# A change to a kernel

A Trainium2 kernel in raw Bass. Each change is traced through the code before it is run; then its result is given, and at the end why.

## The inputs

From the reference program:

~~~python
D_MODEL = 1024
BATCH = 1
SEQ = 512
DEPTH = 1
DEC_BATCH = 8
DEC_SEQ = 8
PAST_LEN = 1024
PAGE_SIZE = 128
POOL_WIDTH = D_MODEL // 2
POOL_WINDOWS = (2, 4, 8, 16)
POOL_GROUPS = len(POOL_WINDOWS)
POOL_GROUP_WIDTH = POOL_WIDTH // POOL_GROUPS
POOL_STATE = max(POOL_WINDOWS) - 1
HEAD_DIM = 64
N_HEADS = (D_MODEL - POOL_WIDTH) // HEAD_DIM
N_KV = 2
REP = N_HEADS // N_KV
NSA_WIDTH = N_HEADS * HEAD_DIM
KV_WIDTH = N_KV * HEAD_DIM
L_CMP = 32
STRIDE = 16
L_SEL = 64
TOP_N = 16
WINDOW = 512
N_BUCKETS = 32
MAX_DIST = 128
D_FF = ((8 * D_MODEL // 3 + 127) // 128) * 128
IN_WIDTH = POOL_WIDTH + NSA_WIDTH + 6 * KV_WIDTH + 3 * N_HEADS
ALPHA = (2.0 * DEPTH) ** 0.25
BETA = (8.0 * DEPTH) ** -0.25
Q_BLOCK = 64
LN_EPS = 1e-5
NEG = -1e30
kernel_name = "hymba_pool_nsa_macaron_decode_step"
~~~

The reference program's inputs, by name, type and shape:

~~~text
x_prompt: float32 [1, 512, 1024]
x_sample: float32 [8, 8, 1024]
c_prompt: float32 [1, 1024]
c_sample: float32 [8, 1024]
cache_k_cmp: float32 [1, 80, 128, 2, 64]
cache_v_cmp: float32 [1, 80, 128, 2, 64]
cache_k_slc: float32 [1, 80, 128, 2, 64]
cache_v_slc: float32 [1, 80, 128, 2, 64]
page_table: int32 [8, 8]
state_k_win: float32 [1, 8, 512, 2, 64]
state_v_win: float32 [1, 8, 512, 2, 64]
state_pool: float32 [1, 8, 15, 512]
w_ada: float32 [1, 1024, 9216]
b_ada: float32 [1, 9216]
ln_gain: float32 [1, 3, 1024]
ln_bias: float32 [1, 3, 1024]
w_ffn1_in: float32 [1, 1024, 5632]
w_ffn1_out: float32 [1, 2816, 1024]
w_ffn2_in: float32 [1, 1024, 5632]
w_ffn2_out: float32 [1, 2816, 1024]
w_in: float32 [1, 1024, 1816]
w_phi_k1: float32 [1, 2048, 64]
w_phi_k2: float32 [1, 64, 64]
w_phi_v1: float32 [1, 2048, 64]
w_phi_v2: float32 [1, 64, 64]
cmp_pos: float32 [1, 32, 64]
w_pool: float32 [1, 4, 128, 128]
pool_scale: float32 [1, 512]
w_out: float32 [1, 1024, 1024]
rel_bias: float32 [8, 32]
~~~

## The kernel

This version passes the check below. Parts that the changes do not touch are left out, as marked.

~~~python
from contextlib import ExitStack
import numpy as np
import concourse.bass as bass
from concourse import mybir
F32 = mybir.dt.float32
F32R = mybir.dt.float32r
I32 = mybir.dt.int32
ALU = mybir.AluOpType
ACT = mybir.ActivationFunctionType
AX = mybir.AxisListType
P = 128
D = 1024
KT = D // P
TP = 512
NB = 8
NI = 8
TS = NB * NI
# ... lines 18 to 23 stand in the diff
PAST, PAGE = 1024, 128
NPG = PAST // PAGE
WIN = 512
LC, STR = 32, 16
CP = (TP - LC) // STR + 1
# ... lines 29 to 33 left out
ALPHA = 2.0 ** 0.25
# ... lines 35 to 38 left out
QSC = -(DH ** -0.5)
EOFF = 128
BTW = EOFF + PAST + NI
# ... lines 42 to 50 stand in the diff
    CH0[_n], SL0[_n] = _c, tuple(_s)
    _c, _s = _c + _k, [_s[0] + _a, _s[1] + _b]
NCHUNK = _c
PV_BADA, PV_G, PV_B, PV_PS = 0, 72, 96, 120
PV_N = 124
SHIFT = (0, 24, 48)
SCALE = (8, 32, 56)
GATE = (16, 40, 64)
ACOL = 256
ADA_PRE, ADA_IN, ADA_OUT = 8, FT, 36 - 8 - FT
# ... lines 61 to 66 left out
def build(nc, x_prompt, x_sample, c_prompt, c_sample, cache_k_cmp, cache_v_cmp, cache_k_slc, cache_v_slc,
# ... lines 68 to 73 left out
    with ExitStack() as ctx:
        def sb(name, shape, dt=F32, where=ctx):
            return where.enter_context(nc.sbuf_tensor(name, shape, dt))
        def sem(name):
            return ctx.enter_context(nc.semaphore(name))
        XT = sb("XT", [P, KT, T])
        RAW = sb("RAW", [P, 2, WCH])
        WH = sb("WH", [P, 2, WCH], F32R)
        WL = sb("WL", [P, 2, WCH], F32R)
        AW = sb("AW", [P, 2, WCH])
        ADA = sb("ADA", [P, 72, NC])
        PV = sb("PV", [P, PV_N])
        CT = sb("CT", [P, KT, 32])
        SEL = sb("SEL", [P, NC])
        IDN = sb("IDN", [P, P])
        ONE = sb("ONE", [P, P])
        EPSC = sb("EPSC", [P, 1])
        IX = sb("IX", [1, NB * NPG], I32)
        T2 = sb("T2", [P, 2, T])
        RSUM = sb("RSUM", [P, P])
        COV = sb("COV", [P, NBLK])
        JV = sb("JV", [P, NBLK - 3])
# ... lines 96 to 101 stand in the diff
        HH = sb("HH", [P, FT, T], F32R, over)
        HL = sb("HL", [P, FT, T], F32R, over)
        over.close()
        AR2N, AR1N = 2 * KT * T, 2 * FT * T
        AR2 = sb("AR2", [P, AR2N])
        AR1 = sb("AR1", [P, AR1N])
# ... lines 108 to 120 left out
        ps = ctx.enter_context(nc.psum_tensor("ps", [P, 8, 512], F32))
# ... lines 122 to 126 left out
        chunk_mm = sem("chunk_mm")
        slot_free = [sem("slot_free0"), sem("slot_free1")]
# ... lines 129 to 143 left out
        ct_ready = sem("ct_ready")
        pv_t = sem("pv_t")
        x_t = sem("x_t")
# ... lines 147 to 159 stand in the diff
        us_ready = sem("us_ready")
# ... lines 161 to 170 stand in the diff
            return ap.rearrange("p (h t) -> p h t", h=2)
        def tile_at(tensor, m):
            return tensor[:, ds(m, 1), :].rearrange("p a (h t) -> p (a h) t", h=2)
        def load_chunk(sp, n, slot, parts):
            sp.wait_ge(split_done, n + 1)
            for dst, src in parts:
                sp.dma_start(dst, src).then_inc(raw_full[slot], 16)
# ... lines 178 to 191 left out
        def lo(dve, n, slot):
            dve.wait_ge(hi_done, n + 1)
            nc.vector.tensor_tensor(WL[:, slot, :], RAW[:, slot, :], WH[:, slot, :].bitcast(F32),
                                    ALU.subtract).then_inc(split_done, 1)
        def first_pair(pe, ph, made):
            pe.wait_ge(split_done, CH0[ph] + 1 + 3)
            for s in range(2):
                pe.wait_ge(slot_free[s], SL0[ph][s] + 1)
            for k in range(KT):
                pe.wait_ge(u_split, made + k + 1)
                for s in range(2):
                    w = (CH0[ph] + s) % 2
                    for q, (W, R) in enumerate(((WH, UH), (WH, UL), (WL, UH))):
                        for h in range(2):
                            mm = nc.tensor.matmul(ps[:, 2 * s + h, 0:HT], W[:, w, k * P:(k + 1) * P],
                                                  R[:, k, h * HT:(h + 1) * HT], start=(k == 0 and q == 0),
# ... lines 208 to 216 stand in the diff
                    for h in range(2):
                        mm = nc.tensor.matmul(ps[:, 2 * uslot + h, 0:HT], W[:, wslot, k * P:(k + 1) * P],
                                              R[:, k0 + k, h * HT:(h + 1) * HT],
                                              start=(first and k == 0 and q == 0),
                                              stop=(last and k == nk - 1 and q == 2))
            mm.then_inc(chunk_mm, 1)
        def next_chunk(ph, j):
            names = [q[0] for q in PHASES if q[1]]
            sizes = {q[0]: q[1] for q in PHASES}
            if j + 1 < sizes[ph]:
                return ph, j + 1
            i = names.index(ph) + 1
            return (names[i], 0) if i < len(names) else None
        def split_args(ph, j, it=None, per=0):
            n = CH0[ph] + j
            slot = n % 2
            k = (j - (slot - CH0[ph]) % 2) // 2
            full = landed(ph, slot, k)
            if it is not None:
                n = n + it * per
                full = full + it * (16 * DMAS[ph] * (per // 2))
            return n, slot, full
        AFTER = ("ffn1_in", "w_in", "ffn2_in")
        UCNT = (0, 1, 3)
        def mod_dve(m, i):
            buf = T2[:, m % 2, :]
# ... lines 243 to 252 left out
            nc.vector.tensor_tensor(us, us, sh, ALU.add).then_inc(u32_ready, 1)
        def mod_lo(dve, m, i):
            dve.wait_ge(uh_done, KT * UCNT[i] + m + 1)
            nc.vector.tensor_tensor(UL[:, m, :], T2[:, m % 2, :], UH[:, m, :].bitcast(F32),
                                    ALU.subtract).then_inc(u_split, 1)
# ... lines 258 to 329 stand in the diff
                xs = XT[:, m, TP:T].rearrange("p (b t) -> p b t", b=NB)
                us = T2[:, m % 2, TP:T].rearrange("p (b t) -> p b t", b=NB)
                sc = ADA[:, SCALE[mod] + m, 1:NC].unsqueeze(2).to_broadcast([P, NB, NI])
                sh = ADA[:, SHIFT[mod] + m, 1:NC].unsqueeze(2).to_broadcast([P, NB, NI])
# ... lines 334 to 342 stand in the diff
            buf = T2[:, 0, :]
            nc.vector.tensor_tensor(buf[:, 0:HT].unsqueeze(1), ps[:, 2 * s:2 * s + 1, 0:HT],
                                    g[:, :, 0:1].to_broadcast([P, 1, HT]), ALU.mult)
            nc.vector.tensor_tensor(buf[:, HT:TP].unsqueeze(1), ps[:, 2 * s + 1:2 * s + 2, 0:TP - HT],
                                    g[:, :, 0:1].to_broadcast([P, 1, TP - HT]), ALU.mult)
            nc.vector.tensor_tensor(buf[:, TP:T].rearrange("p (b t) -> p b t", b=NB),
                                    ps[:, 2 * s + 1, TP - HT:HT].rearrange("p (b t) -> p b t", b=NB),
                                    g[:, 0, 1:NC].unsqueeze(2).to_broadcast([P, NB, NI]),
                                    ALU.mult).then_inc(slot_free[s], 1)
            nc.vector.drain()
            nc.vector.scalar_tensor_tensor(out=XT[:, ds(m, 1), :], in0=XT[:, ds(m, 1), :], scalar=ALPHA,
                                           in1=buf.unsqueeze(1), op0=ALU.mult, op1=ALU.add)
            nc.vector.drain()
            nc.vector.tensor_tensor(RS[:, :].unsqueeze(1), RS[:, :].unsqueeze(1), XT[:, ds(m, 1), :], ALU.add)
        def ffn_pe(pe, i):
# ... lines 358 to 376 left out
            pe.wait_ge(hl_done, FT * i + 1)
            def out_body(it, ada):
                for s in range(2):
                    pe.wait_ge(slot_free[s], SL0[b][s] + 1 + it)
                    k0 = 0
                    n = it * 2 + (s + ADA_PRE + ADA_IN)
                    for c, nk in enumerate(OUTK):
                        j = 3 * s + c
                        product(pe, CH0[b] + it * 6 + j, (CH0[b] + j) % 2, s, k0, nk, HH, HL, c == 0, c == 2)
                        k0 += nk
                        if ada and c < 2:
# ... lines 388 to 398 stand in the diff
                in_act(act, i, a, 0, j, split_args(a, j + 1) if j else None)
            with act.Fori(1, FT // 2 - 1) as it:
                for j in range(4):
                    in_act(act, i, a, it, j, split_args(a, j + 1, it, 4))
# ... lines 403 to 407 left out
            with act.Fori(0, KT // 2 - 1) as it:
                for j in range(6):
                    hi(act, *split_args(b, j + 1, it, 6))
                    if i == 1 and j % 3 == 1:
                        ada_copy(act, it * 2 + (j // 3 + ADA_PRE + ADA_IN), j // 3, 1)
            for j in range(6):
# ... lines 414 to 419 stand in the diff
            if i == 1 and j == 2:
                ada_copy(act, it * 2 + ADA_PRE, 0, 1)
            f = it * 2 + j // 2
            if j % 2 == 0:
                act.wait_ge(chunk_mm, CH0[a] + it * 4 + (j + 3))
                nc.scalar.activation(tok2(MU[:, :]), psv(0), ACT.Silu).then_inc(slot_free[0], 1)
            else:
                act.wait_ge(slot_free[1], SL0[a][1] + 2 + it * 2 + j // 2)
                nc.scalar.activation(HH[:, ds(f, 1), :], T2[:, 0, :].unsqueeze(1), ACT.Copy).then_inc(hh_done, 1)
# ... lines 429 to 442 left out
        def ffn_dve(dve, i):
# ... lines 444 to 457 left out
            if i == 2:
                dve.wait_ge(ln_out, 2 * KT)
            def out_body(it, nxts):
                for s in range(2):
                    for c in range(3):
                        nx = nxts(3 * s + c)
                        if nx:
                            lo(dve, nx[0], nx[1])
                    residual(dve, it * 2 + s, s, 0 if i == 1 else 2, CH0[b] + it * 6 + (3 * s + 2 + 3))
# ... lines 467 to 478 stand in the diff
            w2v = w2[0].rearrange("(k p) n -> p k n", p=P)
            with sp.Fori(0, FT // 2) as it:
                for j in range(4):
                    slot = (CH0[a] + j) % 2
                    col = (it * 2 + j // 2) * P + (j % 2) * FF
# ... lines 484 to 487 left out
            def out_body(it, ada):
                for j in range(6):
                    slot = (CH0[b] + j) % 2
                    c = j % 3
                    k0, nk = sum(OUTK[:c]), OUTK[c]
                    load_chunk(sp, CH0[b] + it * 6 + j, slot,
                               [(RAW[:, slot, 0:nk * P].rearrange("p (k n) -> p k n", k=nk),
                                 w2v[:, k0:k0 + nk, ds((it * 2 + j // 3) * P, P)])])
                    if ada and j % 3 < 2:
                        ada_load(sp, it * 2 + (j // 3 + ADA_PRE + ADA_IN), j % 3)
# ... lines 498 to 507 left out
        def ada_part(pe, n, odd, half, pre=None):
            if half == 0:
                pe.wait_ge(ada_s, n + 1)
            if pre is None:
                pe.wait_ge(ada_full[half], (n - ADA_PRE) * 16 + 16)
                src = AW[:, half, :]
            else:
                pe.wait_ge(apre_full[n], 16)
                src = pre[:, half * 4 * ACOL:(half + 1) * 4 * ACOL]
# ... lines 517 to 553 left out
        def ada_evac_out(dve):
            dve.wait_ge(ada_sum, 2 + ADA_PRE + 1 + ADA_IN + ADA_OUT)
            ada_evac(2 * (ADA_PRE + ADA_IN), 5, 0, 2 * ADA_OUT)
            nc.vector.tensor_scalar(ADA[:, SCALE[2]:SCALE[2] + 8, :], ADA[:, SCALE[2]:SCALE[2] + 8, :], 1.0, None, ALU.add)
            nc.vector.tensor_scalar(ADA[:, GATE[2]:GATE[2] + 8, :], ADA[:, GATE[2]:GATE[2] + 8, :], 0.5, None, ALU.mult)
            nc.vector.drain()
            ada_fold(2)
# ... lines 561 to 565 left out
        QT = v1["QT"].rearrange("p (m t) -> p m t", m=15)
        NAT = v1["NAT"].rearrange("p (t n) -> p t n", t=5)
        NATP = v1["PX"][:, 0:1024].rearrange("p (t n) -> p t n", t=2)
        MKC, MVC, MKS, MVS, MKW, MVW, MG = 8, 9, 10, 11, 12, 13, 14
# ... lines 570 to 573 left out
        def win_parts(slot, c0, c1):
            wv = w_in[0].rearrange("(k p) n -> p k n", p=P)
            dst = RAW[:, slot, :].rearrange("p (k n) -> p k n", k=KT)
            return [(dst[:, :, 0:64], wv[:, :, c0]), (dst[:, :, 64:128], wv[:, :, c1])]
        NATG = []
# ... lines 579 to 583 left out
        def attn_sp(sp):
# ... lines 585 to 611 left out
            dst = RAW[:, slot, :].rearrange("p (k n) -> p k n", k=KT)
# ... lines 613 to 616 left out
            def out_load(q, j):
                slot = (n0 + j) % 2
                cols = ds((q + j) * P, P)
                dst = RAW[:, slot, :].rearrange("p (k n) -> p k n", k=KT)
# ... lines 621 to 666 left out
        def attn_pool(pool):
# ... lines 668 to 704 left out
            A_, B_ = PX[:, 0:528], PX[:, 528:1056]
            C_ = PX[:, 1056:1240].rearrange("p (b t) -> p b t", b=NB)
            D_ = PX[:, 1240:1424].rearrange("p (b t) -> p b t", b=NB)
# ... lines 708 to 713 left out
            for g, w in enumerate(POOLW):
# ... lines 715 to 718 left out
                cur, nxt, cs_, ns_ = A_, B_, C_, D_
# ... lines 720 to 766 left out
        def nat_pe(pe, k0, k1):
            for k in range(k0, k1):
                t, tiles, dst = NATG[k]
# ... lines 770 to 775 left out
        def nat_act(act, k0, k1):
            for k in range(k0, k1, 2):
                t, tiles, dst = NATG[k]
# ... lines 779 to 781 left out
        def nat_dve(dve, k0, k1):
            for k in range(k0 + 1, k1, 2):
                t, tiles, dst = NATG[k]
# ... lines 785 to 787 left out
        def attn_pe(pe):
# ... lines 789 to 909 left out
            def turn_keys(it):
                pe.wait_ge(ksn_full, it * 256 + 256)
                pe.wait_ge(kwn_full, it * 32 + 32)
                for k in range(6):
                    pe.wait_ge(sk_a, it * 6 + (k + 1))
                    for j in range(4):
                        src = KSN[:, k // 2, 4 * (k % 2) + j, :] if k < 4 else KWN[:, k - 4, j, :]
                        mm = nc.tensor.transpose(ps[:, 4 + k % 2, j * P:(j + 1) * P], src, IDN[:, :])
                    mm.then_inc(sk_t, 1)
            def pair_pe(it, last):
# ... lines 920 to 981 left out
                nc.tensor.transpose(ps[:, 6, 256:384], OW[:, :], IDN[:, :]).then_inc(so_t, 1)
            turn_keys(0)
            with pe.Fori(0, 3) as it:
# ... lines 985 to 995 stand in the diff
                act.wait_ge(chunk_mm, n + 3)
                dst = QT[:, ds(m, 1), :].rearrange("p a (h t) -> p (a h) t", h=2)
                nc.scalar.activation(dst, psv(s), ACT.Copy, scale=scale).then_inc(slot_free[s], 1)
# ... lines 999 to 1009 left out
            act.wait_ge(chunk_mm, CH0[a] + 14 + 3)
            nc.scalar.activation(tok2(QT[0:24, MG, :]), ps[0:24, 0:2, 0:HT], ACT.Sigmoid).then_inc(slot_free[0], 1)
# ... lines 1012 to 1045 left out
            with act.Fori(0, REP) as it:
                for i in range(16):
# ... lines 1048 to 1052 left out
                    if i % 2 == 1:
                        k = i - 1
                        nk = (item(k)[1] + 1) * P
# ... lines 1056 to 1061 left out
            for g in range(4):
                act.wait_ge(pm_mm, g + 1)
                b = 4 + 2 * (g % 2)
                nc.scalar.activation(tok2(QT[:, g, :]), ps[:, b:b + 2, 0:HT], ACT.Copy,
                                     scale=PV[:, PV_PS + g:PV_PS + g + 1]).then_inc(pm_done, 1)
            def keys(it):
                act.wait_ge(ss_mm, it + 1)
                for k in range(6):
                    act.wait_ge(sk_t, it * 6 + (k + 7))
                    dst = KTS[:, k // 2, 512 * (k % 2):512 * (k % 2) + 512] if k < 4 else KTW[:, k - 4, 0:512]
# ... lines 1072 to 1107 left out
            act.wait_ge(pm_done, 4)
            act.wait_ge(kv_out, 16 * KV_STORES)
            for m in range(KT):
# ... lines 1111 to 1116 stand in the diff
                n, slot, _f = split_args(*next_chunk(a, j))
                lo(dve, n, slot)
            dve.wait_ge(win_done, 15)
# ... lines 1120 to 1135 left out
            for t in range(4):
                n, m0 = 8 * t + 7, 384 - P * t + 31
# ... lines 1138 to 1167 left out
            with dve.Fori(0, REP) as it:
# ... lines 1169 to 1177 left out
                def evac(i):
                    nk = (item(i)[1] + 1) * P
# ... lines 1180 to 1211 left out
            with dve.Fori(0, 4) as it:
# ... lines 1213 to 1267 left out
                nc.vector.tensor_tensor(OW[:, 0:DH], OW[:, 0:DH], SO[:, 2], ALU.add).then_inc(ow_ready, 1)
                nc.vector.drain()
            for m in range(KT):
                dve.wait_ge(uh_done, KT * 2 + m + 1)
                nc.vector.tensor_tensor(UL[:, m, :], QT[:, m, :], UH[:, m, :].bitcast(F32), ALU.subtract).then_inc(u_split, 1)
            nc.vector.memset(RS[:, :], 0.0)
            nc.vector.drain()
            dve.wait_ge(ln_out, KT)
# ... lines 1276 to 1284 stand in the diff
        W2K, W2V, POSN, HG = (v2[k] for k in ("W2K", "W2V", "POSN", "HG"))
        WPHI = AW[:, :, :].rearrange("p v (l n) -> p v l n", l=LP)
        PG = AR1[:, 15 * T:15 * T + 2 * NB * PAST].rearrange("p (s j n) -> p s j n", s=2 * NB, j=NPG // 2)
        oPM = 15 * T + NB * PAST - 4 * LP * 32
        PM = AR1[:, oPM:oPM + 4 * LP * 32].rearrange("p (v g l n) -> p v g l n", v=2, g=NG, l=LP)
# ... lines 1290 to 1292 left out
        KSN = v3["KSN"].rearrange("p (b j n) -> p b j n", b=2, j=NPG)
        KWN = v3["KWN"].rearrange("p (b j n) -> p b j n", b=2, j=4)
        VWN = v3["VWN"].rearrange("p (b j n) -> p b j n", b=2, j=4)
        KTS = v3["KTS"].rearrange("p (b t) -> p b t", b=2)
        KTW = v3["KTW"].rearrange("p (b t) -> p b t", b=2)
# ... lines 1298 to 1326 left out
        BV = MU[:, 144:146]
# ... lines 1328 to 1340 left out
        pconv = sem("pconv")
        hg_ready = sem("hg_ready")
        cmp2 = sem("cmp2")
# ... lines 1344 to 1350 stand in the diff
        wpl_in = sem("wpl_in")
        pm_mm, pm_done = sem("pm_mm"), sem("pm_done")
        cs_mm, cx_ready, cp_ready, ct2_ready = sem("cs_mm"), sem("cx_ready"), sem("cp_ready"), sem("ct2_ready")
# ... lines 1354 to 1428 left out
        def prompt_blocks(eng, kv):
            for g in range(NG):
                for q in range(2):
                    src = QT[64 * g:64 * g + 64, MKC + kv, :]
                    src = bass.AP(src.tensor, src.offset + q, [list(src.ap[0]), [2, LP], [STR, CP]])
                    dst = PM[64 * q:64 * q + 64, kv, g, :, 0:CP]
# ... lines 1435 to 1443 left out
        def compress_evac(eng, kv, q):
            for b in range(NB):
# ... lines 1446 to 1448 left out
                for g in range(NG):
                    dst = KT8[64 * q:64 * q + 64, g, b]
                    src = ps[64 * g:64 * g + 64, 2 * (b % 2) + q, :].rearrange("p (j l) -> p l j", l=8)
# ... lines 1452 to 1463 left out
        def compress_gelu(act, kv):
# ... lines 1465 to 1471 left out
            nc.scalar.activation(HG[:, NB * CS:NB * CS + CP], ps[:, 6 + kv, 0:CP], ACT.Gelu_apprx_tanh,
                                 bias=BV[:, kv:kv + 1]).then_inc(hg_ready, 1)
        block = ctx.enter_context(nc.Block())
        @block.sync
        def _(sp):
            sp.dma_start(CN[0:1, :], c_prompt).then_inc(c_in, 16)
            sp.dma_start(CN[1:NC, :], c_sample).then_inc(c_in, 16)
            for at, src in ((PV_BADA, b_ada[0].rearrange("(t p) -> t p", p=P)),
# ... lines 1480 to 1482 left out
                sp.dma_start(PVN[at:at + src.shape[0], :], src).then_inc(vec_in, 16)
            for t in range(4):
                sp.dma_start(XN[:, t, :], x_prompt[0, t * P:(t + 1) * P, :]).then_inc(x_in, 16)
            sp.dma_start(XN[0:TS, 4, :], x_sample.rearrange("b t n -> (b t) n")).then_inc(x_in, 16)
            sp.dma_start(TAB[0:NH, :], rel_bias).then_inc(tab_in, 16)
            sp.dma_start(IX[:, :], page_table.rearrange("(a b) n -> a (b n)", a=1)).then_inc(ix_in, 16)
            for n in range(ADA_PRE):
                sp.dma_start(APRE[n].rearrange("p (k n) -> p k n", k=KT),
                             wav[:, :, n * ACOL:(n + 1) * ACOL]).then_inc(apre_full[n], 16)
# ... lines 1492 to 1503 stand in the diff
            nc.gpsimd.memset(IDN[:, :], 0.0)
            nc.gpsimd.memset(CT[:, :, :], 0.0)
            nc.gpsimd.memset(SEL[:, :], 0.0)
            nc.gpsimd.memset(ONE[:, :], 1.0)
# ... lines 1508 to 1539 left out
            for dst, top in ((BT, BTW - EOFF), (BW, WIN)):
                nc.gpsimd.tensor_copy(dst[0:NH, EOFF:EOFF + ex], TAB[0:NH, 0:ex])
                for b in range(ex, NBKT):
                    lo_, hi_ = runs[b], min(runs[b + 1], top)
                    last = nc.gpsimd.tensor_copy(dst[0:NH, EOFF + lo_:EOFF + hi_],
                                                 TAB[0:NH, b:b + 1].to_broadcast([NH, hi_ - lo_]))
            last.then_inc(bt_ready, 1)
# ... lines 1547 to 1549 left out
            for g in range(2):
                pool.sem_inc(added[g], 1)
# ... lines 1552 to 1557 stand in the diff
            act.sem_inc(ada_s, 2)
            act.sem_inc(sk_a, 2)
            act.sem_inc(so_a, 1)
            act.wait_ge(c_in, 32)
            nc.scalar.activation(CSL[0:NC, :], CN[0:NC, :], ACT.Silu).then_inc(c_silu, 1)
            act.wait_ge(c_t, 1)
            act.wait_ge(consts, 1)
            nc.scalar.activation(CT[:, :, 0:NC], ps[:, 6, 0:KT * NC].rearrange("p (k c) -> p k c", c=NC),
                                 ACT.Copy).then_inc(ct_ready, 1)
            for f in range(KT):
# ... lines 1568 to 1570 left out
                nc.scalar.activation(XT[:, f, TP:T], ps[:, 2 * s + 1, 0:TS], ACT.Copy).then_inc(slot_free[s], 1)
# ... lines 1572 to 1580 left out
            ln_act(act, 0, 1)
            attn_act(act)
# ... lines 1583 to 1592 stand in the diff
            pe.sem_inc(ada_mm, 2)
            pe.sem_inc(ada_sum, 2)
            pe.sem_inc(s_mm, 1)
            pe.sem_inc(t_done, 4)
            pe.sem_inc(av_done, 2)
            pe.sem_inc(sk_t, 6)
            pe.sem_inc(ss_mm, 1)
            pe.sem_inc(sav_done, 1)
# ... lines 1601 to 1606 left out
            nc.tensor.transpose(ps[:, 4, 0:PV_N], PVN[0:PV_N, :], IDN[0:PV_N, 0:PV_N]).then_inc(pv_t, 1)
# ... lines 1608 to 1628 left out
            ln_pe(pe, 2)
            for s in range(2):
# ... lines 1631 to 1650 stand in the diff
            dve.sem_inc(hl_done, 1)
            dve.sem_inc(kt_d, 2)
            dve.sem_inc(x_ready, 4)
            dve.sem_inc(comb[0], 1)
            dve.sem_inc(comb[1], 1)
            dve.sem_inc(sx_slc, 1)
            dve.sem_inc(so_comb, 1)
            dve.sem_inc(slot_free[0], 1)
            dve.sem_inc(slot_free[1], 1)
# ... lines 1660 to 1666 left out
            dve.wait_ge(slot_free[0], 5)
            dve.wait_ge(slot_free[1], 5)
# ... lines 1669 to 1676 left out
            ln_dve(dve, 0, 1)
            attn_dve(dve)
# ... lines 1679 to 1688 stand in the diff
        'cmp_pos', 'w_pool', 'pool_scale', 'w_out', 'rel_bias']
_KVP, _KVS, _KVW = (1, 1, TP, NG, DH), (1, NB, NI, NG, DH), (1, NB, WIN, NG, DH)
_OUTS = [((1, TP, D), 'float32'), ((NB, NI, D), 'float32')] + [(_KVP, 'float32')] * 6 + [((1, 1, PST, 512), 'float32')] \
# ... lines 1692 to 1709 left out
~~~

## The check

Each version is built for the chip and then run in the instruction-level simulator with its race detector on. The run must end, and the outputs must be finite and agree with the reference within bounds. A version can fail by a data race, a semaphore race, a deadlock, NaN or inf, wrong values, a read of memory that it has not written, or a refusal by the build. The simulator fills memory that was never written with NaN and refuses most reads of bytes that still belong to an earlier tile.

## Change 1, to the kernel above

~~~diff
--- before.py
+++ after.py
@@ -18,6 +18,7 @@
 T = TP + TS
 HT = T // 2
 NC = 1 + NB
+TT, NT = 96, T // 96
 FF = 2816
 FT = FF // P
 NH, NG, REP, DH = 8, 2, 4, 64
@@ -42,9 +43,9 @@
 BWW = EOFF + WIN + NI
 WCH = KT * P
 OUTK = (8, 7, 7)
-PHASES = [("setup", 0, 4, 4), ("ffn1_in", 2 * FT, FT, FT), ("ffn1_out", 3 * KT, 4, 4), ("ln0", 0, 1, 1),
-          ("w_in", 15, 8, 7), ("w_out", 8, 4, 4), ("ln1", 0, 1, 1), ("ffn2_in", 2 * FT, FT, FT),
-          ("ffn2_out", 3 * KT, 4, 4), ("ln2", 0, 1, 1), ("y", 0, 3, 2)]
+PHASES = [("setup", 0, 4, 4), ("ffn1_in", 2 * FT, FT, FT), ("ffn1_out", 3 * KT, 4, 4), ("ln0", 0, 1, 0),
+          ("w_in", 15, 8, 7), ("w_out", 8, 4, 4), ("ln1", 0, 1, 0), ("ffn2_in", 2 * FT, FT, FT),
+          ("ffn2_out", 3 * KT, 4, 4), ("ln2", 0, 1, 0), ("y", 0, 3, 2)]
 CH0, SL0 = {}, {}
 _c, _s = 0, [0, 0]
 for _n, _k, _a, _b in PHASES:
@@ -96,6 +97,7 @@
         RCN = sb("RCN", [P, PST])
         MU = sb("MU", [P, T])
         RS = sb("RS", [P, T])
+        STT = sb("STT", [TT, 9 * NT])
         over = ExitStack()
         UH = sb("UH", [P, KT, T], F32R, over)
         UL = sb("UL", [P, KT, T], F32R, over)
@@ -147,13 +149,15 @@
         ada_ready = sem("ada_ready")
         bt_ready = sem("bt_ready")
         bt_out = sem("bt_out")
-        sum_ready = sem("sum_ready")
-        stat_mm = sem("stat_mm")
+        stat_in, stat_mm = sem("stat_in"), sem("stat_mm")
+        PIVOT_SUM, PIVOT, Z_SUM, Z_LAST, MEAN, RSTD = (lambda i, q=q: 6 * i + q + 1 for q in range(6))
+        PIVOT_MM, PIVOT_BC, PART_MM, ZLAST_MM, SQLAST_MM, MEAN_BC, RSTD_BC = (lambda i, q=q: 7 * i + q + 1 for q in range(7))
+        dev_ready = sem("dev_ready")
+        sq_ready = sem("sq_ready")
+        sq_summed = sem("sq_summed")
+        var_ready, sd_ready = sem("var_ready"), sem("sd_ready")
+        mu_copied = sem("mu_copied")
         centered = sem("centered")
-        sq_ready = sem("sq_ready")
-        sq_added = sem("sq_added")
-        var_mm = sem("var_mm")
-        sd_ready = sem("sd_ready")
         normed = sem("normed")
         ln_out = sem("ln_out")
         u32_ready = sem("u32_ready")
@@ -161,10 +165,20 @@
         xn_read = sem("xn_read")
         uh_done = sem("uh_done")
         u_split = sem("u_split")
-        y_t = sem("y_t")
+        y_t = [sem("y_t0"), sem("y_t1")]
         y_a, y_d = sem("y_a"), sem("y_d")
         y_out = sem("y_out")
         YN = AR1[:, 0:5 * D].rearrange("p (t n) -> p t n", t=5)
+        def y_bank(t, half):
+            return ((0, 1, 2, 3, 2), (6, 7, 0, 1, 3))[half][t]
+        def y_evac(eng, t, half):
+            n = P if t < 4 else TS
+            eng.wait_ge(y_t[half], t + 1)
+            dst, src = YN[0:n, t, half * 512:half * 512 + 512], ps[0:n, y_bank(t, half), :]
+            if eng is nc.scalar:
+                nc.scalar.activation(dst, src, ACT.Copy).then_inc(y_a, 1)
+            else:
+                nc.vector.tensor_copy(dst, src).then_inc(y_d, 1)
         def psv(s):
             return ps[:, 2 * s:2 * s + 2, 0:HT]
         def tok2(ap):
@@ -208,9 +222,11 @@
                                                   stop=(k == KT - 1 and q == 2))
                     if k == KT - 1:
                         mm.then_inc(chunk_mm, 1)
-        def product(pe, n, wslot, uslot, k0, nk, RH, RL, first, last, made=None):
+        def product(pe, n, wslot, uslot, k0, nk, RH, RL, first, last, made=None, hook=None):
             pe.wait_ge(split_done, n + 3)
             for k in range(nk):
+                if hook is not None and k == 6:
+                    hook()
                 if made is not None:
                     pe.wait_ge(u_split, made + k + 1)
                 for q, (W, R) in enumerate(((WH, RH), (WH, RL), (WL, RH))):
@@ -258,72 +274,142 @@
         def mod_hi(act, m, i):
             act.wait_ge(u32_ready, KT * i + m + 1)
             nc.scalar.activation(UH[:, m, :], T2[:, m % 2, :], ACT.Copy).then_inc(uh_done, 1)
-        SQ = AR2[:, 0:KT * T].rearrange("p (m t) -> p m t", m=KT)
+        SQA = AR2[:, 0:KT * T].rearrange("p (m t) -> p m t", m=KT)
+        SQB = AR1[:, AR1N - KT * T:AR1N].rearrange("p (m t) -> p m t", m=KT)
+        SQS = (SQA, SQB, SQA)
+        PIV, ZA, QA, MUS, DEV, REST, VAR, SDV, RSV = (STT[:, q * NT:(q + 1) * NT] for q in range(9))
+        BMU, BRS = ps[:, 6:8, 0:HT], ps[:, 4:6, 0:HT]
+        OWN = 4
+        def token_sums(src, bank, col):
+            for j in range(NT):
+                mm = nc.tensor.matmul(ps[0:TT, bank, col + j:col + j + 1], src[:, j * TT:(j + 1) * TT], ONE[:, 0:1],
+                                      start=True, stop=True)
+            return mm
+        def token_spread(stat, bank):
+            for j in range(NT):
+                mm = nc.tensor.matmul(ps[:, bank + j // 3, (j % 3) * TT:(j % 3 + 1) * TT],
+                                      stat[:, j:j + 1].to_broadcast([TT, P]), IDN[0:TT, 0:TT], start=True, stop=True)
+            return mm
+        def pivot_sums(pe, i):
+            pe.wait_ge(stat_in, PIVOT_SUM(i))
+            token_sums(RS, 4, 0).then_inc(stat_mm, 1)
+        def pivot_spread(pe, i):
+            pe.wait_ge(stat_in, PIVOT(i))
+            token_spread(PIV, 6).then_inc(stat_mm, 1)
+        def part_sums(pe, i):
+            pe.wait_ge(stat_in, Z_SUM(i))
+            token_sums(RS, 4, 0)
         def ln_pe(pe, i):
-            s0, s1 = SL0[f"ln{i}"]
-            pe.wait_ge(sum_ready, i + 1)
-            pe.wait_ge(slot_free[0], s0 + 1)
-            for h in range(2):
-                mm = nc.tensor.matmul(ps[:, h, 0:HT], ONE[:, :], RS[:, h * HT:(h + 1) * HT], start=True, stop=True)
-            mm.then_inc(stat_mm, 1)
-            pe.wait_ge(slot_free[1], s1 + 1)
-            for m in range(0, KT, 2):
-                pe.wait_ge(sq_added, (KT * i + m) // 2 + 1)
-                for h in range(2):
-                    mm = nc.tensor.matmul(ps[:, 2 + h, 0:HT], ONE[:, :], SQ[:, m, h * HT:(h + 1) * HT],
-                                          start=(m == 0), stop=(m == KT - 2))
-            mm.then_inc(var_mm, 1)
-        def add_squares(dve, i, m):
-            dve.wait_ge(sq_ready, KT * i + m + 2)
-            nc.vector.tensor_tensor(SQ[:, m, :], SQ[:, m, :], SQ[:, m + 1, :], ALU.add).then_inc(sq_added, 1)
+            pe.wait_ge(sq_summed, i + 1)
+            token_sums(SQS[i][:, 0, :], 4, NT).then_inc(stat_mm, 1)
+            pe.wait_ge(stat_in, Z_LAST(i))
+            token_sums(XT[:, KT - 1, :], 5, 0).then_inc(stat_mm, 1)
+            pe.wait_ge(slot_free[0], SL0[f"ln{i}"][0] + 1)
+            pe.wait_ge(sq_ready, KT * (i + 1))
+            token_sums(SQS[i][:, KT - 1, :], 0, 0).then_inc(stat_mm, 1)
+            pe.wait_ge(stat_in, MEAN(i))
+            token_spread(MUS, 6).then_inc(stat_mm, 1)
+            pe.wait_ge(stat_in, RSTD(i))
+            token_spread(RSV, 4).then_inc(stat_mm, 1)
+        def pivot_dve(dve, i, tiles):
+            dve.wait_ge(stat_mm, PIVOT_MM(i))
+            nc.vector.tensor_scalar(PIV, ps[0:TT, 4, 0:NT], 1.0 / (tiles * P), None, ALU.mult).then_inc(stat_in, 1)
+        def deviations(dve, i, m0, m1):
+            dve.wait_ge(stat_mm, PIVOT_BC(i))
+            for m in range(m0, m1):
+                nc.vector.tensor_tensor(tok2(SQS[i][:, m, :]), tok2(XT[:, m, :]), BMU, ALU.subtract).then_inc(dev_ready, 1)
+        def squares(act, i, m0, m1):
+            for m in range(m0, m1):
+                act.wait_ge(dev_ready, KT * i + m + 1)
+                nc.scalar.activation(SQS[i][:, m, :], SQS[i][:, m, :], ACT.Square).then_inc(sq_ready, 1)
+        def residual_last(dve, i, gate, count):
+            dve.wait_ge(chunk_mm, count)
+            g, z, buf = ADA[:, GATE[gate] + KT - 1, :], XT[:, KT - 1, :], T2[:, 0, 0:TS]
+            nc.vector.tensor_tensor(buf.rearrange("p (b t) -> p b t", b=NB),
+                                    ps[:, 3, TP - HT:HT].rearrange("p (b t) -> p b t", b=NB),
+                                    g[:, 1:NC].unsqueeze(2).to_broadcast([P, NB, NI]), ALU.mult)
+            nc.vector.scalar_tensor_tensor(out=z[:, 0:HT], in0=ps[:, 2, 0:HT], scalar=g[:, 0:1], in1=z[:, 0:HT],
+                                           op0=ALU.mult, op1=ALU.add)
+            nc.vector.scalar_tensor_tensor(out=z[:, HT:TP], in0=ps[:, 3, 0:TP - HT], scalar=g[:, 0:1], in1=z[:, HT:TP],
+                                           op0=ALU.mult, op1=ALU.add).then_inc(slot_free[1], 1)
+            nc.vector.drain()
+            nc.vector.tensor_tensor(z[:, TP:T], z[:, TP:T], buf, ALU.add).then_inc(stat_in, 1)
+            nc.vector.drain()
+            deviations(dve, i, KT - 1, KT)
         def ln_dve(dve, i, mod):
-            dve.wait_ge(stat_mm, i + 1)
-            nc.vector.tensor_scalar(tok2(MU[:, :]), psv(0), 1.0 / D, None, ALU.mult).then_inc(slot_free[0], 1)
-            nc.vector.drain()
-            for m in range(KT):
-                nc.vector.tensor_tensor(XT[:, m, :], XT[:, m, :], MU[:, :], ALU.subtract).then_inc(centered, 1)
-                if m % 2 == 1 and m > 1:
-                    add_squares(dve, i, m - 3)
-            add_squares(dve, i, KT - 2)
+            dve.wait_ge(stat_mm, PART_MM(i))
+            nc.vector.tensor_scalar(STT[:, NT:3 * NT], ps[0:TT, 4, 0:2 * NT], 1.0 / D, None, ALU.mult)
+            nc.vector.drain()
+            dve.wait_ge(stat_mm, ZLAST_MM(i))
+            nc.vector.scalar_tensor_tensor(out=MUS, in0=ps[0:TT, 5, 0:NT], scalar=1.0 / D, in1=ZA,
+                                           op0=ALU.mult, op1=ALU.add).then_inc(stat_in, 1)
+            nc.vector.drain()
+            nc.vector.tensor_tensor(DEV, MUS, PIV, ALU.subtract)
+            nc.vector.drain()
+            nc.vector.tensor_tensor(REST, DEV, DEV, ALU.mult)
+            nc.vector.drain()
+            nc.vector.tensor_tensor(REST, QA, REST, ALU.subtract)
+            nc.vector.drain()
+            dve.wait_ge(stat_mm, SQLAST_MM(i))
+            nc.vector.scalar_tensor_tensor(out=VAR, in0=ps[0:TT, 0, 0:NT], scalar=1.0 / D, in1=REST,
+                                           op0=ALU.mult, op1=ALU.add).then_inc(var_ready, 1)
+            nc.vector.drain()
+            dve.sem_inc(slot_free[0], 1)
+            dve.wait_ge(sd_ready, i + 1)
+            nc.vector.reciprocal(RSV, SDV).then_inc(stat_in, 1)
             if mod is not None:
                 lo(dve, *split_args(AFTER[mod], 1)[:2])
-            for h in range(2):
-                dve.wait_ge(sd_ready, 2 * i + h + 1)
-                r = nc.vector.reciprocal(RS[:, h * HT:(h + 1) * HT], MU[:, h * HT:(h + 1) * HT])
-            r.then_inc(slot_free[1], 1)
+            def center(m):
+                if m < OWN:
+                    nc.vector.tensor_tensor(XT[:, m, :], XT[:, m, :], MU[:, :], ALU.subtract)
+            dve.wait_ge(mu_copied, i + 1)
+            center(0)
+            center(1)
+            dve.wait_ge(stat_mm, RSTD_BC(i))
             nc.vector.drain()
             for m in range(KT + 1):
                 if m < KT:
-                    nc.vector.tensor_tensor(XT[:, m, :], XT[:, m, :], RS[:, :], ALU.mult).then_inc(normed, 1)
+                    if m >= OWN:
+                        dve.wait_ge(centered, (KT - OWN) * i + m - OWN + 1)
+                    nc.vector.tensor_tensor(tok2(XT[:, m, :]), tok2(XT[:, m, :]), BRS, ALU.mult).then_inc(normed, 1)
+                    if m + 2 < OWN:
+                        center(m + 2)
                 if mod is not None and m >= 1:
                     mod_lo(dve, m - 1, mod)
         def ln_act(act, i, mod):
-            for m in range(KT):
-                act.wait_ge(centered, KT * i + m + 1)
-                nc.scalar.activation(SQ[:, m, :], XT[:, m, :], ACT.Square).then_inc(sq_ready, 1)
+            squares(act, i, KT - 1, KT)
             if mod is not None:
                 hi(act, *split_args(AFTER[mod], 1))
-            act.wait_ge(var_mm, i + 1)
-            for h in range(2):
-                nc.scalar.activation(MU[:, h * HT:(h + 1) * HT], ps[:, 2 + h, 0:HT], ACT.Sqrt, bias=EPSC[:, :],
-                                     scale=1.0 / D).then_inc(sd_ready, 1)
+            act.wait_ge(var_ready, i + 1)
+            nc.scalar.activation(SDV, VAR, ACT.Sqrt, bias=EPSC[0:TT, :]).then_inc(sd_ready, 1)
+            act.wait_ge(stat_mm, MEAN_BC(i))
+            nc.scalar.activation(tok2(MU[:, :]), BMU, ACT.Copy).then_inc(mu_copied, 1)
             for m in range(KT):
                 act.wait_ge(normed, KT * i + m + 1)
                 if mod is None:
                     nc.scalar.activation(XT[:, m, :], XT[:, m, :], ACT.Identity,
                                          bias=PV[:, PV_B + 8 * i + m:PV_B + 8 * i + m + 1],
                                          scale=PV[:, PV_G + 8 * i + m:PV_G + 8 * i + m + 1]).then_inc(ln_out, 1)
+                    if m == KT // 2:
+                        y_evac(act, 0, 0)
+                        y_evac(act, 1, 0)
                     continue
                 if m >= 2:
                     act.wait_ge(u_split, KT * UCNT[mod] + m - 1)
-                for out in (T2[:, m % 2, 0:TP], UH[:, m, 0:TP]):
-                    a = nc.scalar.activation(out, XT[:, m, 0:TP], ACT.Identity, bias=ADA[:, SHIFT[mod] + m, 0:1],
-                                             scale=ADA[:, SCALE[mod] + m, 0:1])
-                a.then_inc(xn_read, 1)
-                act.wait_ge(us_ready, KT * i + m + 1)
-                nc.scalar.activation(UH[:, m, TP:T], T2[:, m % 2, TP:T], ACT.Copy).then_inc(uh_done, 1)
+                nc.scalar.activation(T2[:, m % 2, 0:TP], XT[:, m, 0:TP], ACT.Identity, bias=ADA[:, SHIFT[mod] + m, 0:1],
+                                     scale=ADA[:, SCALE[mod] + m, 0:1]).then_inc(xn_read, 1)
+                act.wait_ge(us_ready, KT * (mod - 1) + m + 1)
+                nc.scalar.activation(UH[:, m, :], T2[:, m % 2, :], ACT.Copy).then_inc(uh_done, 1)
         def ln_pool(pool, i, mod):
-            for m in range(KT):
+            sq = SQS[i]
+            for m in range(1, KT - 1):
+                pool.wait_ge(sq_ready, KT * i + m + 1)
+                pool.drain()
+                a = nc.gpsimd.tensor_tensor(sq[:, 0, :], sq[:, 0, :], sq[:, m, :], ALU.add)
+            a.then_inc(sq_summed, 1)
+            def center(m):
+                nc.gpsimd.tensor_tensor(XT[:, m, :], XT[:, m, :], MU[:, :], ALU.subtract).then_inc(centered, 1)
+            def modulated(m):
                 pool.wait_ge(normed, KT * i + m + 1)
                 if m >= 2:
                     pool.wait_ge(u_split, KT * UCNT[mod] + m - 1)
@@ -334,9 +420,18 @@
                 nc.gpsimd.tensor_tensor(us, xs, sc, ALU.mult)
                 pool.drain()
                 nc.gpsimd.tensor_tensor(us, us, sh, ALU.add).then_inc(us_ready, 1)
-                pool.wait_ge(xn_read, KT * i + m + 1)
-                nc.gpsimd.tensor_scalar(XT[:, m, :], XT[:, m, :], PV[:, PV_G + 8 * i + m:PV_G + 8 * i + m + 1],
-                                        PV[:, PV_B + 8 * i + m:PV_B + 8 * i + m + 1], ALU.mult, ALU.add).then_inc(ln_out, 1)
+            pool.wait_ge(mu_copied, i + 1)
+            center(OWN)
+            for m in range(KT):
+                if mod is not None:
+                    modulated(m)
+                if 1 <= m < KT - OWN:
+                    center(OWN + m)
+            if mod is not None:
+                for m in range(KT):
+                    pool.wait_ge(xn_read, KT * (mod - 1) + m + 1)
+                    nc.gpsimd.tensor_scalar(XT[:, m, :], XT[:, m, :], PV[:, PV_G + 8 * i + m:PV_G + 8 * i + m + 1],
+                                            PV[:, PV_B + 8 * i + m:PV_B + 8 * i + m + 1], ALU.mult, ALU.add).then_inc(ln_out, 1)
         def residual(dve, m, s, gate, count):
             dve.wait_ge(chunk_mm, count)
             g = ADA[:, ds(m + GATE[gate], 1), :]
@@ -388,11 +483,23 @@
                             ada_part(pe, n, s, c)
                     if ada:
                         ada_add(pe, n, s, 5, it * (4 * NC) + s * 2 * NC)
-            if i == 1:
-                with pe.Fori(0, ADA_OUT // 2) as it:
-                    out_body(it, True)
-            with pe.Fori(ADA_OUT // 2 if i == 1 else 0, KT // 2) as it:
-                out_body(it, False)
+            assert ADA_OUT // 2 == KT // 2 - 1
+            with pe.Fori(0, KT // 2 - 1) as it:
+                out_body(it, i == 1)
+            it = KT // 2 - 1
+            for s in range(2):
+                pe.wait_ge(slot_free[s], SL0[b][s] + 1 + it)
+                k0 = 0
+                for c, nk in enumerate(OUTK):
+                    j = 3 * s + c
+                    product(pe, CH0[b] + it * 6 + j, (CH0[b] + j) % 2, s, k0, nk, HH, HL, c == 0, c == 2)
+                    k0 += nk
+                    if j == 0:
+                        pivot_sums(pe, 2 * i - 2)
+                    elif j == 1:
+                        pivot_spread(pe, 2 * i - 2)
+                    elif j == 4:
+                        part_sums(pe, 2 * i - 2)
         def ffn_act(act, i):
             a, b = f"ffn{i}_in", f"ffn{i}_out"
             for j in range(4):
@@ -414,6 +521,10 @@
                 nxt = next_chunk(b, 6 * (KT // 2 - 1) + j)
                 if nxt:
                     hi(act, *split_args(*nxt))
+                if j == 2:
+                    squares(act, 2 * i - 2, 0, 4)
+                elif j == 3:
+                    squares(act, 2 * i - 2, 4, KT - 1)
         def in_act(act, i, a, it, j, nxt):
             if nxt:
                 hi(act, *nxt)
@@ -467,12 +578,27 @@
                 nc.vector.drain()
             with dve.Fori(0, KT // 2 - 1) as it:
                 out_body(it, lambda j: split_args(b, j + 1, it, 6))
-            out_body(KT // 2 - 1, lambda j: (lambda q: split_args(*q) if q else None)(
-                next_chunk(b, 6 * (KT // 2 - 1) + j)))
-            nc.vector.drain()
-            dve.sem_inc(sum_ready, 1)
-            if i == 1:
-                ada_evac_out(dve)
+            nc.vector.drain()
+            dve.sem_inc(stat_in, 1)
+            it, q = KT // 2 - 1, 2 * i - 2
+            for j in range(6):
+                nxt = next_chunk(b, 6 * it + j)
+                if nxt:
+                    lo(dve, *split_args(*nxt)[:2])
+                if j == 0:
+                    if i == 1:
+                        ada_evac_out(dve)
+                    pivot_dve(dve, q, KT - 2)
+                elif j == 2:
+                    deviations(dve, q, 0, 4)
+                    residual(dve, KT - 2, 0, 0 if i == 1 else 2, CH0[b] + it * 6 + (2 + 3))
+                    nc.vector.drain()
+                    dve.sem_inc(stat_in, 1)
+                elif j == 3:
+                    deviations(dve, q, 4, KT - 1)
+                    nc.vector.tensor_scalar(XT[:, KT - 1, :], XT[:, KT - 1, :], ALPHA, None, ALU.mult)
+                    nc.vector.drain()
+            residual_last(dve, q, 0 if i == 1 else 2, CH0[b] + it * 6 + (5 + 3))
         def ffn_sp(sp, i, w1, w2):
             a, b = f"ffn{i}_in", f"ffn{i}_out"
             w1v = w1[0].rearrange("(k p) n -> p k n", p=P)
@@ -985,11 +1111,14 @@
                 pair_pe(it, False)
             pair_pe(3, True)
             a = "w_out"
-            with pe.Fori(0, 4) as it:
-                for j in range(2):
-                    pe.wait_ge(slot_free[j], SL0[a][j] + 1 + it)
-                    product(pe, it * 2 + (CH0[a] + j), (CH0[a] + j) % 2, j, 0, KT, UH, UL, True, True,
-                            made=2 * KT if j == 0 else None)
+            for j in range(KT):
+                s = j % 2
+                pe.wait_ge(slot_free[s], SL0[a][s] + 1 + j // 2)
+                hook = {4: pivot_sums, 7: part_sums}.get(j)
+                product(pe, CH0[a] + j, (CH0[a] + j) % 2, s, 0, KT, UH, UL, True, True, made=2 * KT if j == 0 else None,
+                        hook=hook and (lambda: hook(pe, 1)))
+                if j == 4:
+                    pivot_spread(pe, 1)
         def attn_act(act):
             a = "w_in"
             def evac(m, s, scale, n):
@@ -1111,6 +1240,8 @@
                 nc.scalar.activation(UH[:, m, :], QT[:, m, :], ACT.Copy).then_inc(uh_done, 1)
             for j in range(8):
                 hi(act, *split_args(*next_chunk("w_out", j)))
+                if j >= 5:
+                    squares(act, 1, 3 * j - 15, min(3 * j - 12, KT - 1))
         def attn_dve(dve):
             a = "w_in"
             for j in range(1, 15):
@@ -1276,9 +1407,19 @@
             for j in range(8):
                 n, slot, _f = split_args(*next_chunk("w_out", j))
                 lo(dve, n, slot)
+                if j == 4:
+                    pivot_dve(dve, 1, 4)
+                elif j >= 5:
+                    deviations(dve, 1, 3 * j - 15, min(3 * j - 12, KT - 1))
+                if j == KT - 1:
+                    nc.vector.tensor_scalar(XT[:, j, :], XT[:, j, :], ALPHA, None, ALU.mult)
+                    nc.vector.drain()
+                    residual_last(dve, 1, 1, CH0["w_out"] + j + 3)
+                    continue
                 residual(dve, j, j % 2, 1, CH0["w_out"] + j + 3)
-            nc.vector.drain()
-            dve.sem_inc(sum_ready, 1)
+                if j in (3, KT - 2):
+                    nc.vector.drain()
+                    dve.sem_inc(stat_in, 1)
         v2 = carve(AR2, AR2N, [("KT8", NB * PAST), ("W2K", P), ("W2V", P), ("POSN", P), ("HG", 536)])
         LP = LC // 2
         KT8 = v2["KT8"].rearrange("p (g b l j) -> p g b l j", g=NG, b=NB, l=8)
@@ -1344,7 +1485,6 @@
         kc_ready, vc_ready = sem("kc_ready"), sem("vc_ready")
         gs_in, sb_in = sem("gs_in"), sem("sb_in")
         rev_done = sem("rev_done")
-        cb_ready = sem("cb_ready")
         gn_t, gn_ready = sem("gn_t"), sem("gn_ready")
         spn_in, spn_t, exs_ready = sem("spn_in"), sem("spn_t"), sem("exs_ready")
         pooled = sem("pooled")
@@ -1492,12 +1632,13 @@
             ffn_sp(sp, 1, w_ffn1_in, w_ffn1_out)
             attn_sp(sp)
             ffn_sp(sp, 2, w_ffn2_in, w_ffn2_out)
-            for t in range(5):
-                sp.wait_ge(y_a, t + 1)
-                sp.wait_ge(y_d, t + 1)
+            for t, half, done, count in ((0, 0, y_a, 1), (1, 0, y_a, 2), (2, 0, y_d, 1), (3, 0, y_d, 2), (4, 0, y_d, 3),
+                                         (0, 1, y_a, 3), (1, 1, y_d, 4), (2, 1, y_a, 4), (3, 1, y_d, 5), (4, 1, y_a, 5)):
+                sp.wait_ge(done, count)
                 dst = y_p[0, t * P:(t + 1) * P, :] if t < 4 else y_s.rearrange("b t n -> (b t) n")
-                sp.dma_start(dst, YN[0:P if t < 4 else TS, t, :]).then_inc(y_out, 16)
-            sp.wait_ge(y_out, 5 * 16)
+                sp.dma_start(dst[:, half * 512:half * 512 + 512],
+                             YN[0:P if t < 4 else TS, t, half * 512:half * 512 + 512]).then_inc(y_out, 16)
+            sp.wait_ge(y_out, 10 * 16)
             final_waits(sp)
         @block.gpsimd
         def _(pool):
@@ -1552,6 +1693,7 @@
             ln_pool(pool, 0, 1)
             attn_pool(pool)
             ln_pool(pool, 1, 2)
+            ln_pool(pool, 2, None)
         @block.scalar
         def _(act):
             act.sem_inc(kt_a, 2)
@@ -1583,10 +1725,8 @@
             ln_act(act, 1, 2)
             ffn_act(act, 2)
             ln_act(act, 2, None)
-            for t in range(5):
-                n = P if t < 4 else TS
-                act.wait_ge(y_t, t + 1)
-                nc.scalar.activation(YN[0:n, t, 0:512], ps[0:n, 2 * t % 8, :], ACT.Copy).then_inc(y_a, 1)
+            for t in (0, 2, 4):
+                y_evac(act, t, 1)
         @block.tensor
         def _(pe):
             pe.sem_inc(chunk_mm, 2)
@@ -1631,20 +1771,24 @@
                 pe.wait_ge(slot_free[s], SL0["y"][s] + 1)
             def y_tile(t, m):
                 n = P if t < 4 else TS
-                return nc.tensor.transpose(ps[0:n, 2 * t % 8 + m // 4, (m % 4) * P:(m % 4 + 1) * P],
+                return nc.tensor.transpose(ps[0:n, y_bank(t, m // 4), (m % 4) * P:(m % 4 + 1) * P],
                                            XT[:, m, t * P:t * P + n], IDN[:, :])
-            for m in range(KT - 1):
+            for m in range(KT):
                 pe.wait_ge(ln_out, 2 * KT + m + 1)
                 for t in range(4):
-                    y_tile(t, m)
-            pe.wait_ge(ln_out, 3 * KT)
-            for t in range(4):
-                y_tile(t, KT - 1).then_inc(y_t, 1)
-            pe.wait_ge(y_a, 1)
+                    if m == 4 and t >= 2:
+                        pe.wait_ge(y_a, t - 1)
+                    mm = y_tile(t, m)
+                    if m % 4 == 3:
+                        mm.then_inc(y_t[m // 4], 1)
             pe.wait_ge(y_d, 1)
-            for m in range(KT):
-                mm = y_tile(4, m)
-            mm.then_inc(y_t, 1)
+            for k in range(4):
+                mm = y_tile(4, k)
+            mm.then_inc(y_t[0], 1)
+            pe.wait_ge(y_d, 2)
+            for k in range(4, KT):
+                mm = y_tile(4, k)
+            mm.then_inc(y_t[1], 1)
         @block.vector
         def _(dve):
             dve.sem_inc(split_done, 2)
@@ -1679,10 +1823,8 @@
             ln_dve(dve, 1, 2)
             ffn_dve(dve, 2)
             ln_dve(dve, 2, None)
-            for t in range(5):
-                n = P if t < 4 else TS
-                dve.wait_ge(y_t, t + 1)
-                nc.vector.tensor_copy(YN[0:n, t, 512:D], ps[0:n, 2 * t % 8 + 1, :]).then_inc(y_d, 1)
+            for t, half in ((2, 0), (3, 0), (4, 0), (1, 1), (3, 1)):
+                y_evac(dve, t, half)
 _INS = ['x_prompt', 'x_sample', 'c_prompt', 'c_sample', 'cache_k_cmp', 'cache_v_cmp', 'cache_k_slc', 'cache_v_slc',
         'page_table', 'state_k_win', 'state_v_win', 'state_pool', 'w_ada', 'b_ada', 'ln_gain', 'ln_bias',
         'w_ffn1_in', 'w_ffn1_out', 'w_ffn2_in', 'w_ffn2_out', 'w_in', 'w_phi_k1', 'w_phi_k2', 'w_phi_v1', 'w_phi_v2',
~~~

### Trace

1. Hunks in diff order.
- TT=96 and NT=576//96=6.
- PHASES: ln0, ln1 and ln2 now take slot 0 once and slot 1 never.
- STT [96,54] is added (216 bytes).
- Semaphores: sum_ready, var_mm and sq_added go; stat_in, stat_mm, dev_ready, sq_summed, var_ready, mu_copied and a two-entry y_t come in.
- y_bank and y_evac are added; product gets a hook.
- The layernorm is rewritten on PE, DVE, ACT and Pool, with SQA over UH, SQB at the end of AR1, and banks 0, 4-7.
- ln_act now fills UH from T2; ln_pool sums squares and centers tiles 4-7.
- The FFN output's last iteration is unrolled on PE, and squares, deviations and pivot_dve are added to it on ACT and DVE; w_out is unrolled on PE with hooks.
- cb_ready is removed; the y stores are split into halves; ln_pool(2, None) is added.

2. stat_in, raised by DVE alone. FFN: `dve.sem_inc(stat_in, 1)` after the Fori gives 1, pivot_dve 2, the inc after residual(6) 3, residual_last 4, MUS 5, RSV 6. These equal PIVOT_SUM(0) to RSTD(0). w_out: after j=3 it is 7, pivot 8, after j=6 9, last 10, MUS 11, RSV 12. stat_mm: pivot sums 1, spread 2, parts 3 (part_sums itself has no inc), last z 4, last square 5, mean 6, rstd 7; the next norm starts at 8. All counts agree.

3. Does the unrolled FFN tail deadlock? PE runs chunk 18, then pivot_sums waits for 1, given after tile 5's residual, which needs only chunk 17. DVE does lo(19), then pivot_dve. PE runs chunk 19 and pivot_spread. DVE has done lo(20) at j=1 and lo(21) at j=2 before waiting for PIVOT_BC. Residual 6 needs chunk 20, already split. part_sums comes after chunk 22, whose lo is at j=3. No cycle.

4. w_out tail: the hook at j=4, k=6 waits for 7, given after residual 3 and chunk 3. DVE j=4 did lo(chunk 5) first. At j=5, 6, 7 deviations cover 0-2, 3-5, 6, and the ACT squares match. The hook at j=7 needs residual 6, which needs chunk 6. The lambda reads `hook` inside the same trip, so late binding does no harm. No cycle.

5. PSUM. token_sums writes [96,1] columns, and each start=True clears bits, not data. Bank 4 is rewritten by part_sums only after pivot_dve has read it (Z_SUM follows PIVOT). Bank 0 waits for slot_free[0]; DVE returns it after VAR and a drain. Banks 4-5 get the rstd spread after RSTD, behind the reads of ps 4 and 5. Banks 6-7 get the mean after MEAN, behind the last deviations. Each spread fills 3*96=288 columns per bank. The banks used by the left-out parts of ada_part are not visible.

6. Arithmetic. ZA and QA are STT 6:18, matching bank columns 0:12. The variance is mean((x-p)^2)-(mu-p)^2, with tile 7 added separately. PIV divides by 6*128 in the FFN and 4*128 in w_out, matching RS at those points. residual_last forms g*ps+ALPHA*x with drains around the buffer. Values are right if reads are ordered.

7. y. Half 0 uses banks 0,1,2,3,2 and half 1 uses 6,7,0,1,3. At m=4, t=2 waits y_a 1 (bank 0 empty) and t=3 waits y_a 2 (bank 1 empty). ACT drains those two after its m=4 step, and PE's m=4 needs ln_out 21, given before them. Tile 4 waits y_d 1 for bank 2 and y_d 2 for bank 3. DVE order (2,0),(3,0),(4,0),(1,1),(3,1) and ACT order (0,0),(1,0),(0,1),(2,1),(4,1) match the SP counts 1-5. This closes.

8. Same-engine reads in the new ln_act. It writes `nc.scalar.activation(T2[:, m % 2, 0:TP], XT[:, m, 0:TP], ...).then_inc(xn_read, 1)`, then `act.wait_ge(us_ready, KT * (mod - 1) + m + 1)`, then `nc.scalar.activation(UH[:, m, :], T2[:, m % 2, :], ACT.Copy)`. The copy now reads columns 0:512, which ACT itself just wrote. Does the wait prove that write finished? For ln0, m=0 the wait is us_ready>=1. Pool raises it in modulated(0) after `pool.wait_ge(normed, 1)`; it touches only T2 512:576 and waits on xn_read only in the later affine loop. At m=2 it also waits u_split, which follows tile 0's UH, not tile 2's T2 write. Nothing from this T2 write reaches the wait, and there is no drain.

9. Is ACT queue order enough? The Trainium skill's VectorE page reports that without a semaphore a same-engine read-after-write was read stale, and names the same for a ScalarE accumulator output used as the next scale. The kernel treats ACT this way too: pm_done is raised by ACT's activations into QT, and `act.wait_ge(pm_done, 4)` on ACT stands before its copies UH <- QT. The removed code wrote T2 and UH separately from XT, and read back only the columns Pool had written. So the new pair is an unordered write and read of T2 0:512, on every m and in both ln0 and ln1.

10. DVE in ln_dve. center(0) and center(1) are followed by a drain. In the loop m=0 issues mult(0) then center(2); m=1 issues mult(1), center(3), mod_lo(0); m=2 reads XT[2] in mult(2). mod_lo(0) waits for uh_done from normed of tile 0, issued before center(2), so it does not cover center(2). In ln2, only mult(1) and center(3) lie between. The same page says one intervening op removes the measured staleness, so on silicon this one is milder, but no drain or semaphore orders XT[2] and XT[3]. A detector that counts only those would report it too.

11. Pool: the square sum drains before each add, and centered counts 4 per norm, matched by `(KT - OWN) * i + m - OWN + 1`. The affine pass waits xn_read, so XT is not overwritten under ACT's read. MU is refilled by ACT in ffn2_in only after all normed, which follow every center. SQA over UH is rewritten only after the last square sums.

12. Weighing. Counts, slots, banks and the arithmetic close. What stays open is same-engine ordering: DVE center(2)/mult(2) in ln0 and, with no other operation between, ACT's T2 write and read in ln0. Both are met in the first norm on every schedule. The forecast is a data race on SBUF; a pass would need the detector to accept queue order on ACT and DVE, against the drains and self-waits the kernel uses elsewhere.

Verdict before the run: it fails with a data race (chance of passing: 23 in 100).

### Result

The version failed with a data race.

~~~text
RaceCondition: Single-core race (core 0)
READ(T2) without proper synchronization with prior op WRITE(T2) which is Activation instruction #187, but this READ is only synchronized with Activation instructions through #186.
Prior Instruction I-3149 : ACT Activation wait:S[normed]>=1 out=[dt.float32@T2_set:[[1152, 128], [1, 512]]] in=[dt.float32@XT_set:[[4608, 128], [1, 512]], dt.float32@ADA_set+216:[[648, 128], [1, 1]], dt.float32@ADA_set+288:[[648, 128], [1, 1]], 0] func=ActivationFunctionType.Identity  update:S[xn_read]++1
Current Instruction I-3151 : ACT Activation wait:S[us_ready]>=1 out=[dt.float32r@UH_set:[[4608, 128], [1, 576]]] in=[dt.float32@T2_set:[[1152, 128], [1, 576]], 0, 1, 0] func=ActivationFunctionType.Copy  update:S[uh_done]++1
~~~

## Trying a fix

Steps 8 and 9 found it: I-3149 writes T2 0:512 and raises xn_read; I-3151, waiting only for us_ready>=1, reads it, synchronized through #186, not #187. ACT must await its own xn_read. Step 10's DVE center/mult pair on XT[2], XT[3] needs one drain.

~~~diff
--- before.py
+++ after.py
@@ -372,4 +372,6 @@
                     if m >= OWN:
                         dve.wait_ge(centered, (KT - OWN) * i + m - OWN + 1)
+                    elif m == 2:
+                        nc.vector.drain()
                     nc.vector.tensor_tensor(tok2(XT[:, m, :]), tok2(XT[:, m, :]), BRS, ALU.mult).then_inc(normed, 1)
                     if m + 2 < OWN:
@@ -400,4 +402,5 @@
                                      scale=ADA[:, SCALE[mod] + m, 0:1]).then_inc(xn_read, 1)
                 act.wait_ge(us_ready, KT * (mod - 1) + m + 1)
+                act.wait_ge(xn_read, KT * (mod - 1) + m + 1)
                 nc.scalar.activation(UH[:, m, :], T2[:, m % 2, :], ACT.Copy).then_inc(uh_done, 1)
         def ln_pool(pool, i, mod):
~~~

xn_read rises once per tile in ln0 and ln1, so KT * (mod - 1) + m + 1 counts exactly the T2 write just issued and cannot deadlock. The drain at m == 2 stands after center(2) and center(3) and before both their multiplications. No count or space changes. The remaining risk is a further race or PSUM fault that the first stop hid, perhaps in left-out lines; the printed counts close, so a pass is likelier. Chance of passing: 77 in 100.

The patched version passed the check.

The pass confirms that ACT's wait on its own `xn_read` ends the reported race, and no further report follows in the simulator; the patched version was not run on a chip. The wait cures the fault and keeps the copy of UH from T2. The drain at `m == 2` matches a hazard read from the code; no run tested it alone, so its need is not proven.

## Why change 1 failed

The deciding rule comes from the message: queue order on ACT does not order a write before a read of the same bytes. The Trainium skill's VectorE page agrees, saying that AWS's compiler treats a same-engine read-after-write as needing a semaphore. Before the change, `UH[:, m, 0:TP]` was computed straight from XT, and ACT read back only Pool's columns, which `us_ready` covered. The page's measured stale reads are DVE pairs and a ScalarE accumulator output used as `scale`; this plain ACT pair is not among them, so harm on a chip is not settled.

The trace in hindsight. Step 8 decided it: it named the exact pair and found that the wait on Pool's semaphore does not cover ACT's write. Step 9 supplied the rule. Step 1 has a harmless slip: `stat_mm` does not come in with the change, since the earlier kernel already had it. The result settles step 12's doubt about ACT: queue order is not accepted there. It does not settle step 10's DVE pair, since the message names only T2. The patched version drains before the multiplies of tiles 2 and 3; whether that pair would have been reported alone was not run. Step 5 left the banks of `ada_part` open because those lines are left out; the pass of the patched version raises no report there, in the simulator only.

To carry over. When a change makes an ACT instruction read bytes that ACT itself has just written, check that a drain, or a wait for an increment ordered after that write, stands between them. The writer's own increment serves; another engine's serves only if that engine raised it after waiting for the write, which Pool's `us_ready` did not. Do the same for DVE operations interleaved in a software pipeline.
